# One layer: gated delta rule, spatial gating and gated feed-forward network

A Trainium2 kernel in Tile, and a series of changes to it. Each change is traced through the code, then its result is given.

The kernel runs one layer over 576 token columns: 64 columns of eight sampled sequences and 512 of a prompt. Most large products go through `fm`, which streams weight blocks through pool `wp`, splits them into high and low `F32R` parts to go with activations already split, and sums three partial products on `TE` into the two-slot `mmps` tiles of PSUM. The delta-rule part loops over four groups of two heads in pool `dp`: it convolves `pre` with four taps, inverts triangular blocks on 32-row pieces passed through DRAM, and carries the state `St` over four prompt chunks while the samples go through `ZT`. `S` and `V` evacuate PSUM and do the elementwise work, `G` clears and copies small tiles, and loads and stores are issued from `nc.sync` and `nc.gpsimd`. Tile derives all semaphores from the recorded reads and writes of each tile, and a slot passes on only when every access of its former tile is done.

## The inputs

The reference program's inputs, by name, type and shape:

~~~text
x_prompt: float32 [1, 512, 1024]
x_sample: float32 [8, 8, 1024]
state_delta: float32 [1, 8, 8, 128, 128]
state_conv: float32 [1, 8, 3, 3072]
norm_pre_mix: float32 [1, 1024]
w_in: float32 [1, 1024, 8208]
conv_w: float32 [1, 4, 3072]
a_log: float32 [1, 8]
dt_bias: float32 [1, 8]
delta_norm_w: float32 [1, 128]
sgu_ln_w: float32 [1, 1024]
sgu_ln_b: float32 [1, 1024]
w_spatial: float32 [1, 8, 128, 128]
b_spatial: float32 [1, 8, 128]
w_proj_a: float32 [1, 1024, 1024]
w_proj_b: float32 [1, 1024, 1024]
w_out: float32 [1, 1024, 1024]
norm_post_mix: float32 [1, 1024]
norm_pre_ffn: float32 [1, 1024]
w_ffn_in: float32 [1, 1024, 5632]
w_ffn_out: float32 [1, 2816, 1024]
norm_post_ffn: float32 [1, 1024]
~~~

## The kernel

This version passes the check below.

~~~python
from contextlib import ExitStack
import concourse.bass as bass
import concourse.tile as tile
from concourse import mybir
F32 = mybir.dt.float32
F32R = mybir.dt.float32r
AF = mybir.ActivationFunctionType
ALU = mybir.AluOpType
P = 128
D = 1024
KT = 8
NS = 64
NP = 512
T = NS + NP
HALF = T // 2
H = 8
DFF = 2816
FT = DFF // P
NB = 32
EPS = 1e-6
C_Q, C_K, C_V, C_Z, C_AB, C_U, C_VM, C_GA, C_GB = 0, 1024, 2048, 3072, 4096, 4112, 5136, 6160, 7184
CONSTS = ["ident", "ones", "triu", "mneg", "triu_s", "ones_s", "mneg_s", "tril_s", "seqm"]
def _host_consts():
    import numpy as np
    i = np.arange(P)
    s = np.arange(NS)
    same = (s[:, None] // 8) == (s[None, :] // 8)
    up = i[:, None] <= i[None, :]
    ups = same & (s[:, None] <= s[None, :])
    parts = {
        "ident": np.eye(P),
        "ones": np.ones((P, P)),
        "triu": up,
        "mneg": np.where(up, 0.0, -1e30),
        "triu_s": ups,
        "ones_s": same,
        "mneg_s": np.where(ups, 0.0, -1e30),
        "tril_s": ups.T,
        "seqm": (s[:, None] // 8) == np.arange(8)[None, :],
    }
    off, cols = {}, 0
    for n in CONSTS:
        off[n] = (cols, parts[n].shape)
        cols += parts[n].shape[1]
    out = np.zeros((P, cols), np.float32)
    for n in CONSTS:
        o, (r, c) = off[n]
        out[:r, o:o + c] = parts[n]
    return out, off
HOST_CONSTS, CONST_OFF = _host_consts()
def tcol(t):
    return (0, NS) if t == 0 else (NS + P * (t - 1), P)
def build(tc, I, O):
    with ExitStack() as ctx:
        _build(ctx, tc, I, O)
def _build(ctx, tc, I, O):
    nc = tc.nc
    V, S, G, TE = nc.vector, nc.scalar, nc.gpsimd, nc.tensor
    ld = nc.sync.dma_start
    st = nc.gpsimd.dma_start
    x_p, x_s = I["x_prompt"][0], I["x_sample"].rearrange("s t d -> (s t) d")
    w_in = I["w_in"][0]
    def pool(name, bufs, **kw):
        return tc.tile_pool(name=name, bufs=bufs, **kw)
    cst = ctx.enter_context(pool("cst", 1))
    wp = ctx.enter_context(pool("wp", 2))
    xk = ctx.enter_context(pool("xk", 2 * KT))
    mm = ctx.enter_context(pool("mm", 2, space=bass.MemoryType.PSUM))
    pg = ctx.enter_context(pool("pg", 4, space=bass.MemoryType.PSUM))
    dr = ctx.enter_context(pool("dr", 1, space=bass.MemoryType.DRAM))
    def mmt():
        return mm.tile([P, 2, 512], F32, name="mmps", tag="mmps")
    def bank():
        return pg.tile([P, 512], F32, name="bank", tag="bank")
    def tt(out, a, b, op):
        V.tensor_tensor(out=out, in0=a, in1=b, op=op)
    def stt(out, a, s, b, op0, op1):
        V.scalar_tensor_tensor(out=out, in0=a, scalar=s, in1=b, op0=op0, op1=op1)
    def ts(out, a, s1, op0, s2=None, op1=None):
        if op1 is None:
            V.tensor_scalar(out=out, in0=a, scalar1=s1, scalar2=None, op0=op0)
        else:
            V.tensor_scalar(out=out, in0=a, scalar1=s1, scalar2=s2, op0=op0, op1=op1)
    def act(out, a, f, scale=1.0, accum=None):
        S.activation(out=out, in_=a, func=f, scale=scale, accum_out=accum)
    def rsqrt(out, a, eps, tmp, root=None):
        ts(a, a, eps, ALU.add)
        act(out, a, AF.Sqrt)
        V.reciprocal(out=out, in_=out)
        tt(tmp, out, out, ALU.mult)
        tt(tmp, tmp, a, ALU.mult)
        ts(tmp, tmp, -0.5, ALU.mult, 1.5, ALU.add)
        tt(out, out, tmp, ALU.mult)
        if root is not None:
            tt(root, out, a, ALU.mult)
    con = cst.tile([P, HOST_CONSTS.shape[1]], F32, name="con")
    def c(n):
        o, (r, w) = CONST_OFF[n]
        return con[:r, o:o + w]
    ident = c("ident")
    ph0 = ExitStack()
    p0 = ph0.enter_context(pool("p0", 3))
    xt0 = {}
    for t in range(5):
        _, n = tcol(t)
        xt0[t] = p0.tile([P, D], F32, name=f"xt{t}", tag="xt")
        ld(out=xt0[t][:n], in_=x_s if t == 0 else x_p[(t - 1) * P:t * P])
        if t == 0:
            ld(out=con, in_=I["consts"])
    NROW = 121
    feat = p0.tile([P, P], F32, name="feat", bufs=1)
    st(out=feat[0:96], in_=I["conv_w"][0].rearrange("t (n f) -> (t n) f", f=P))
    for r0, nm in ((96, "norm_pre_mix"), (104, "norm_pre_ffn")):
        st(out=feat[r0:r0 + 8], in_=I[nm][0].rearrange("(n f) -> n f", f=P))
    st(out=feat[112:113], in_=I["delta_norm_w"])
    ps = bank()
    TE.transpose(ps[:, 0:113], feat[0:113], ident[0:113, 0:113])
    fcol = cst.tile([P, 113], F32, name="fcol")
    V.tensor_copy(fcol, ps[:, 0:113])
    def convc(tap, tile_i):
        return fcol[:, tap * 24 + tile_i:tap * 24 + tile_i + 1]
    def npm(k):
        return fcol[:, 96 + k:97 + k]
    def npf(k):
        return fcol[:, 104 + k:105 + k]
    dnw = fcol[:, 112:113]
    dtb = cst.tile([P, 2, H], F32, name="dtb")
    st(out=dtb[:, 0], in_=I["dt_bias"][0].partition_broadcast(P))
    st(out=dtb[:, 1], in_=I["a_log"][0].partition_broadcast(P))
    def norm_tile(src, n, junk, sm):
        ss = sm.tile([P, 4], F32, name="ss", tag="ss")
        act(junk[:n], src[:n], AF.Square, scale=1.0 / 32.0, accum=ss[:n, 0:1])
        rsqrt(ss[:n, 1:2], ss[:n, 0:1], EPS, ss[:n, 2:3])
        return ss[:, 1:2]
    def split_fm(src, t, hi, lo, wcol):
        o, n = tcol(t)
        for q in range(2):
            ps = bank()
            for j in range(4):
                k = 4 * q + j
                TE.transpose(ps[:, j * P:j * P + n], src[:n, k * P:(k + 1) * P], ident[:n, :n])
            for j in range(4):
                k = 4 * q + j
                act(hi[k][:, o:o + n], ps[:, j * P:j * P + n], AF.Copy, scale=wcol(k))
                stt(lo[k][:, o:o + n], ps[:, j * P:j * P + n], wcol(k), hi[k][:, o:o + n], ALU.mult, ALU.subtract)
    def fm_tiles(p, nm, tag, n=KT):
        hi = [p.tile([P, T], F32R, name=f"{nm}h{k}", tag=tag) for k in range(n)]
        lo = [p.tile([P, T], F32R, name=f"{nm}l{k}", tag=tag) for k in range(n)]
        return hi, lo
    xh, xl = fm_tiles(xk, "x", "xk")
    for t in range(5):
        _, n = tcol(t)
        junk = p0.tile([P, D], F32, name="junk", tag="junk", bufs=1)
        r = norm_tile(xt0[t], n, junk, p0)
        xs = p0.tile([P, D], F32, name="xs", tag="xs", bufs=2)
        ts(xs[:n], xt0[t][:n], r[:n], ALU.mult)
        split_fm(xs, t, xh, xl, npm)
    ph0.close()
    def wsplit(raw, hi, lo):
        S.copy(out=hi, in_=raw)
        tt(lo, raw, hi, ALU.subtract)
    def wunit(w, col, k0, nk):
        raw = wp.tile([P, KT, P], F32, name="wraw", tag="wraw", bufs=3)
        ld(out=raw[:, :nk], in_=w[k0 * P:(k0 + nk) * P, col:col + P].rearrange("(k p) m -> p k m", p=P))
        hi = wp.tile([P, KT, P], F32R, name="whi", tag="whi")
        lo = wp.tile([P, KT, P], F32R, name="wlo", tag="wlo")
        wsplit(raw[:, :nk], hi[:, :nk], lo[:, :nk])
        return hi, lo
    def fm(w, col, hi, lo, nk=KT):
        ps = mmt()
        for k0 in range(0, nk, KT):
            n = min(KT, nk - k0)
            wh, wl = wunit(w, col, k0, n)
            for j in range(n):
                k = k0 + j
                for i, (a, b) in enumerate(((wh, hi), (wh, lo), (wl, hi))):
                    for hf in range(2):
                        TE.matmul(ps[:, hf, :HALF], lhsT=a[:, j, :], rhs=b[k][:, hf * HALF:(hf + 1) * HALF],
                                  start=(k == 0 and i == 0), stop=(k == nk - 1 and i == 2))
        return ps
    def v2(t):
        return t.rearrange("p (a b) -> p a b", a=2)
    def split(src, hi, lo):
        S.copy(out=hi, in_=src)
        tt(lo, src, hi, ALU.subtract)
    gm = ExitStack()
    gv = gm.enter_context(pool("gv", 1, side="right"))
    vtm = gv.tile([P, 5, D], F32, name="vtm")
    wst = gv.tile([P, 8, P], F32, name="wst")
    wbt = gv.tile([NS, 8, NS], F32, name="wbt")
    bsp = gv.tile([P, 8, P], F32, name="bsp")
    st(out=bsp.rearrange("p g i -> p (g i)"),
       in_=I["b_spatial"].rearrange("l g i -> l (g i)")[0].partition_broadcast(P))
    ab = cst.tile([P, 5, 16], F32, name="ab")
    NV = 1040
    CH = ((0, 346), (346, 694), (694, 1040))
    pw = ExitStack()
    wv = pw.enter_context(pool("wv", 1))
    lnw = wv.tile([P, 2, D], F32, name="lnw")
    st(out=lnw[:, 0], in_=I["sgu_ln_w"][0].partition_broadcast(P))
    st(out=lnw[:, 1], in_=I["sgu_ln_b"][0].partition_broadcast(P))
    wvh, wvl = [], []
    for k in range(KT):
        raw = wv.tile([P, NV], F32, name="vraw", tag="vraw", bufs=2)
        ld(out=raw[:, 0:D], in_=w_in[k * P:(k + 1) * P, C_VM:C_VM + D])
        ld(out=raw[:, D:NV], in_=w_in[k * P:(k + 1) * P, C_AB:C_AB + 16])
        hi = wv.tile([P, NV], F32R, name=f"vh{k}")
        lo = wv.tile([P, NV], F32R, name=f"vl{k}")
        wsplit(raw, hi, lo)
        wvh.append(hi)
        wvl.append(lo)
    for t in range(5):
        o, n = tcol(t)
        pa, pb = mmt(), bank()
        outs = (pa[:, 0, :346], pa[:, 1, :348], pb[:, :346])
        for k in range(KT):
            for i, (a, b) in enumerate(((xh, wvh), (xh, wvl), (xl, wvh))):
                for (c0, c1), ps in zip(CH, outs):
                    TE.matmul(ps, lhsT=a[k][:, o:o + P], rhs=b[k][:, c0:c1],
                              start=(k == 0 and i == 0), stop=(k == KT - 1 and i == 2))
        vt = vtm[:n, t]
        act(vt[:, 0:346], pa[:n, 0, :346], AF.Gelu)
        act(vt[:, 346:694], pa[:n, 1, :348], AF.Gelu)
        act(vt[:, 694:1024], pb[:n, :330], AF.Gelu)
        V.tensor_copy(ab[:, t], pb[:, 330:346])
        bs = wv.tile([P, 2, 6], F32, name="bs", tag="bs", bufs=2)
        mv = wv.tile([P, 4], F32, name="mv", tag="mv", bufs=2)
        for q in range(2):
            V.bn_stats(out=bs[:n, q], in_=vt[:, q * 512:(q + 1) * 512])
        V.bn_aggr(out=mv[:n, 0:2], in_=bs[:n])
        rsqrt(mv[:n, 2:3], mv[:n, 1:2], 1e-5, mv[:n, 3:4])
        ts(vt, vt, mv[:n, 0:1], ALU.subtract, mv[:n, 2:3], ALU.mult)
        tt(vt, vt, lnw[:n, 0], ALU.mult)
        tt(vt, vt, lnw[:n, 1], ALU.add)
        if t == 0:
            st(out=O["cv_s"].rearrange("l s t d -> (l s t) d"), in_=vt)
        if t == 4:
            st(out=O["cv_p"][0, 0], in_=vt)
    wsn = wv.tile([P, 8, P], F32, name="wsn")
    st(out=wsn, in_=I["w_spatial"][0].rearrange("g i j -> i g j"))
    wbn = wv.tile([NS, 8, 8], F32, name="wbn")
    for s in range(8):
        st(out=wbn[s * 8:(s + 1) * 8], in_=I["w_spatial"][0, :, 0:8, 0:8].rearrange("g i j -> i g j"))
    wbe = wv.tile([NS, 8, NS], F32, name="wbe")
    for g in range(8):
        tt(wbe[:, g].rearrange("p (s j) -> p s j", j=8), wbn[:, g].unsqueeze(1).broadcast_to([NS, 8, 8]),
           c("tril_s").rearrange("p (s j) -> p s j", j=8), ALU.mult)
    for q in range(2):
        ps = bank()
        for j in range(4):
            TE.transpose(ps[:, j * P:(j + 1) * P], wsn[:, 4 * q + j], ident)
        tt(wst[:, 4 * q:4 * q + 4], ps.rearrange("p (a b) -> p a b", b=P),
           c("triu").unsqueeze(1).broadcast_to([P, 4, P]), ALU.mult)
    ps = bank()
    for g in range(8):
        TE.transpose(ps[:NS, g * NS:(g + 1) * NS], wbe[:, g], ident[:NS, :NS])
    V.tensor_copy(wbt, ps[:NS].rearrange("p (a b) -> p a b", b=NS))
    pw.close()
    okc = ExitStack()
    ok = okc.enter_context(pool("ok", 17))
    def okt(nm, dt=F32):
        return ok.tile([P, T], dt, name=nm, tag="ok")
    gat = cst.tile([P, 12, 5, H], F32, name="gat")
    X, E1, Z, Z2, GL, BETA, GC, EGN, EKD, SSK, SSQ, SSO = (gat[:, i] for i in range(12))
    a_, b_ = ab[:, :, 0:H], ab[:, :, H:16]
    def bc5(x):
        return x.unsqueeze(1).broadcast_to([P, 5, H])
    tt(X, a_, bc5(dtb[:, 0]), ALU.add)
    stt(E1, X, -1.0, X, ALU.mult, ALU.max)
    act(E1, E1, AF.Exp, scale=-1.0)
    ts(Z, E1, 2.0, ALU.add)
    V.reciprocal(out=Z, in_=Z)
    tt(Z, Z, E1, ALU.mult)
    tt(Z2, Z, Z, ALU.mult)
    ts(GL, Z2, 1.0 / 17.0, ALU.mult, 1.0 / 15.0, ALU.add)
    for q in (13, 11, 9, 7, 5, 3, 1):
        tt(GL, GL, Z2, ALU.mult)
        ts(GL, GL, 1.0 / q, ALU.add)
    tt(GL, GL, Z, ALU.mult)
    ts(X, X, 0.0, ALU.max)
    stt(GL, GL, 2.0, X, ALU.mult, ALU.add)
    act(dtb[:, 1], dtb[:, 1], AF.Exp)
    stt(GL, GL, -1.0, bc5(dtb[:, 1]), ALU.mult, ALU.mult)
    act(BETA, b_, AF.Exp, scale=-1.0)
    ts(BETA, BETA, 1.0, ALU.add)
    V.reciprocal(out=BETA, in_=BETA)
    G.memset(gat[:, 6:12], 1.0)
    gm_s = cst.tile([NS, 8, H], F32, name="gm_s")
    tt(gm_s, GL[:NS, 0].unsqueeze(1).broadcast_to([NS, 8, H]), c("seqm").unsqueeze(2).broadcast_to([NS, 8, H]),
       ALU.mult)
    ps = bank()
    gp = GL[:, 1:5].rearrange("p t h -> p (t h)")
    TE.matmul(ps[:, 0:32], lhsT=c("triu"), rhs=gp, start=True, stop=True)
    TE.matmul(ps[:NS, 32:40], lhsT=c("triu_s"), rhs=GL[:NS, 0], start=True, stop=True)
    TE.matmul(ps[:, 64:96], lhsT=c("ones"), rhs=gp, start=True, stop=True)
    TE.matmul(ps[:NS, 96:104], lhsT=c("ones_s"), rhs=GL[:NS, 0], start=True, stop=True)
    TE.matmul(ps[:, 128:192], lhsT=c("ones")[:NS], rhs=gm_s.rearrange("p s h -> p (s h)"), start=True, stop=True)
    GCp = GC[:, 1:5].rearrange("p t h -> p (t h)")
    EKp = EKD[:, 1:5].rearrange("p t h -> p (t h)")
    V.tensor_copy(GCp, ps[:, 0:32])
    V.tensor_copy(GC[:NS, 0], ps[:NS, 32:40])
    tt(EKp, ps[:, 64:96], GCp, ALU.subtract)
    tt(EKD[:NS, 0], ps[:NS, 96:104], GC[:NS, 0], ALU.subtract)
    EGL = cst.tile([P, 4, H], F32, name="egl")
    EGS = cst.tile([P, 8, H], F32, name="egs")
    act(EGL.rearrange("p t h -> p (t h)"), ps[:, 64:96], AF.Exp)
    act(EGS.rearrange("p t h -> p (t h)"), ps[:, 128:192], AF.Exp)
    act(EKp, EKp, AF.Exp)
    act(EKD[:NS, 0], EKD[:NS, 0], AF.Exp)
    act(EGN, GC, AF.Exp)
    ts(EGN, EGN, -1.0, ALU.mult)
    ps = bank()
    TE.transpose(ps[:40, 0:P], GC.rearrange("p t h -> p (t h)"), ident)
    gcT = cst.tile([40, P], F32, name="gcT")
    V.tensor_copy(gcT, ps[:40, 0:P])
    gcd = dr.tile([H, T], F32, name="gcd")
    for t in range(5):
        o, n = tcol(t)
        st(out=gcd[:, o:o + n], in_=gcT[t * 8:(t + 1) * 8, :n])
    def scr(p, nm, bufs=2, dt=F32):
        return p.tile([P, T], dt, name=nm, tag=nm, bufs=bufs)
    gu = ExitStack()
    up = gu.enter_context(pool("up", 2))
    obh, obl = [], []
    pss = None
    for g in range(8):
        psu = fm(w_in, C_U + g * P, xh, xl)
        ug = scr(up, "ug")
        act(v2(ug), psu[:, :, :HALF], AF.Gelu)
        pm = bank()
        for cc in range(4):
            TE.matmul(pm[:, cc * P:(cc + 1) * P], lhsT=vtm[:, 1 + cc, g * P:(g + 1) * P], rhs=wst[:, g],
                      start=True, stop=True)
        pss = bank()
        TE.matmul(pss[:, :NS], lhsT=vtm[:NS, 0, g * P:(g + 1) * P], rhs=wbt[:, g], start=True, stop=True)
        mx = scr(up, "mx")
        tt(mx[:, NS:].rearrange("p (a b) -> p a b", b=P), pm.rearrange("p (a b) -> p a b", b=P),
           bsp[:, g].unsqueeze(1).broadcast_to([P, 4, P]), ALU.add)
        tt(mx[:, :NS].rearrange("p (a b) -> p a b", b=8), pss[:, :NS].rearrange("p (a b) -> p a b", b=8),
           bsp[:, g, 0:8].unsqueeze(1).broadcast_to([P, 8, 8]), ALU.add)
        tt(mx, mx, ug, ALU.mult)
        hi, lo = okt(f"obh{g}", F32R), okt(f"obl{g}", F32R)
        split(mx, hi, lo)
        obh.append(hi)
        obl.append(lo)
    gm.close()
    pbd = dr.tile([KT, P, T], F32, name="pbd")
    gad = dr.tile([KT, P, T], F32, name="gad")
    pgd = dr.tile([KT, P, T], F32, name="pgd")
    for m in range(KT):
        ps = fm(I["w_proj_b"][0], m * P, obh, obl)
        pbt = scr(up, "ug")
        act(v2(pbt), ps[:, :, :HALF], AF.Copy)
        st(out=pbd[m], in_=pbt)
    gu.close()
    gd = ExitStack()
    dp = gd.enter_context(pool("dp", 1))
    def dt_(shape, nm, bufs=1, dt=F32):
        return dp.tile(shape, dt, name=nm, tag=nm, bufs=bufs)
    sct = dt_([P, 24, 24], "sct")
    for q in range(3):
        scn = dt_([24, D], "we", 1)
        st(out=scn, in_=I["state_conv"][0].rearrange("s r f -> (s r) f")[:, q * D:(q + 1) * D])
        ps = bank()
        for j in range(8):
            TE.transpose(ps[:, j * 24:(j + 1) * 24], scn[:, j * P:(j + 1) * P], ident[:24, :24])
        V.tensor_copy(sct[:, q * 8:(q + 1) * 8], ps[:, 0:192].rearrange("p (a b) -> p a b", b=24))
    XT2 = [dt_([P, 8, P], f"XT{i}") for i in range(2)]
    XS2 = [dt_([NS, 2, NS], f"XS{i}") for i in range(2)]
    XH = dt_([P, 8, NS], "XH")
    ZT = dt_([P, 8, P], "ZT")
    for z in XT2 + XS2 + [XH, ZT]:
        G.memset(z, 0.0)
    oF = [None] * H
    sel = lambda a, h0: a[:, :, h0:h0 + 2]
    for gr in range(4):
        h0 = 2 * gr
        F = {}
        for part in (1, 2, 0):
            psc = bank()
            for hh in range(2):
                ti = part * 8 + h0 + hh
                ps = fm(w_in, ti * P, xh, xl)
                pre = dt_([P, 611], "pre", 2)
                G.memset(pre[:, 0:3], 0.0)
                sv = pre[:, 515:603].rearrange("p (s e) -> p s e", e=11)
                G.tensor_copy(sv[:, :, 0:3], sct[:, ti].rearrange("p (s e) -> p s e", e=3))
                S.copy(out=sv[:, :, 3:11], in_=ps[:, 0, :NS].rearrange("p (s e) -> p s e", e=8))
                S.copy(out=pre[:, 3:227], in_=ps[:, 0, NS:HALF])
                S.copy(out=pre[:, 227:515], in_=ps[:, 1, :HALF])
                lv = dt_([P, 27], "lv", 2)
                G.tensor_copy(lv.rearrange("p (q e) -> p q e", e=3),
                              pre[:, 512:611].rearrange("p (q e) -> p q e", e=11)[:, :, 0:3])
                TE.transpose(psc[:27, hh * P:(hh + 1) * P], lv, ident)
                acc = dt_([P, 603], "acc", 2)
                act(acc[:, 0:600], pre[:, 0:600], AF.Copy, scale=convc(0, ti))
                for tap in range(1, 4):
                    stt(acc[:, 0:600], pre[:, tap:tap + 600], convc(tap, ti), acc[:, 0:600], ALU.mult, ALU.add)
                f = okt(f"f{part}_{h0 + hh}")
                act(f[:, NS:], acc[:, 0:512], AF.Silu)
                act(f[:, :NS].rearrange("p (s e) -> p s e", e=8),
                    acc[:, 515:603].rearrange("p (s e) -> p s e", e=11)[:, :, 0:8], AF.Silu)
                F[part, hh] = f
            csn = dt_([27, 256], "csn", 2)
            V.tensor_copy(csn, psc[:27, 0:256])
            f0 = part * D + h0 * P
            st(out=O["sc_p"][0, 0][:, f0:f0 + 256], in_=csn[0:3])
            st(out=O["sc_s"][0].rearrange("s r f -> (s r) f")[:, f0:f0 + 256], in_=csn[3:27])
        sms = bank()
        jk = lambda: dt_([P, P], "jk", 2)
        for hh in range(2):
            TE.transpose(sms[:NS, hh * P:(hh + 1) * P], F[1, hh][:, :NS], ident)
        for hh in range(2):
            TE.transpose(sms[:NS, 256 + hh * P:256 + (hh + 1) * P], F[2, hh][:, :NS], ident)
        for hh in range(2):
            TE.matmul(sms[NS:P, hh * P:(hh + 1) * P], lhsT=F[0, hh][:, :NS], rhs=ident, start=True, stop=True)
        for hh in range(2):
            act(jk()[:NS], sms[:NS, hh * P:(hh + 1) * P], AF.Square, accum=SSK[:NS, 0, h0 + hh:h0 + hh + 1])
            act(jk()[NS:P], sms[NS:P, hh * P:(hh + 1) * P], AF.Square, accum=SSQ[NS:P, 0, h0 + hh:h0 + hh + 1])
        Kd, Vp = {}, {}
        tpk, tpv = {}, {}
        for hh in range(2):
            h = h0 + hh
            tp = bank()
            for cc in range(4):
                TE.transpose(tp[:, cc * P:(cc + 1) * P], F[1, hh][:, NS + cc * P:NS + (cc + 1) * P], ident)
            for cc in range(4):
                act(jk(), tp[:, cc * P:(cc + 1) * P], AF.Square, accum=SSK[:, 1 + cc, h:h + 1])
            Kd[hh] = dt_([P, 4, P], "Kd", 2)
            tt(Kd[hh], tp.rearrange("p (a b) -> p a b", b=P), EKD[:, 1:5, h:h + 1].broadcast_to([P, 4, P]), ALU.mult)
            tq = bank()
            for cc in range(4):
                TE.transpose(tq[:, cc * P:(cc + 1) * P], F[0, hh][:, NS + cc * P:NS + (cc + 1) * P], ident)
            for cc in range(4):
                act(jk(), tq[:, cc * P:(cc + 1) * P], AF.Square, accum=SSQ[:, 1 + cc, h:h + 1])
        sm = dt_([P, 16, 5, 2], "sm", 2)
        IRK, CC, FQ, SCL, TMP = (sm[:, i] for i in range(5))
        SS = sm[:, 6:16].rearrange("p a t h -> p (a t h)")
        SSv = SS[:, 0:20].rearrange("p (a t h) -> p a t h", a=2, h=2)
        RSv = SS[:, 20:40].rearrange("p (a t h) -> p a t h", a=2, h=2)
        V.tensor_copy(SSv[:, 0], sel(SSK, h0))
        V.tensor_copy(SSv[:, 1], sel(SSQ, h0))
        rsqrt(SS[:, 20:40], SS[:, 0:20], EPS, SS[:, 40:60], SS[:, 60:80])
        RK, RQ = RSv[:, 0], RSv[:, 1]
        V.tensor_copy(IRK, SS[:, 60:70].rearrange("p (t h) -> p t h", h=2))
        V.tensor_copy(FQ, RQ)
        tt(CC, RK, RK, ALU.mult)
        tt(CC, CC, sel(BETA, h0), ALU.mult)
        ts(FQ, FQ, P ** -0.5, ALU.mult)
        Kds = dt_([NS, 2, P], "Kds", 2)
        Vps = dt_([NS, 2, P], "Vps", 2)
        sk = sms[:NS].rearrange("p (a b) -> p a b", b=P)
        tt(Kds, sk[:, 0:2], EKD[:NS, 0, h0:h0 + 2].unsqueeze(2).broadcast_to([NS, 2, P]), ALU.mult)
        tt(Vps, sk[:, 2:4], IRK[:NS, 0].unsqueeze(2).broadcast_to([NS, 2, P]), ALU.mult)
        for hh in range(2):
            tv = bank()
            for cc in range(4):
                TE.transpose(tv[:, cc * P:(cc + 1) * P], F[2, hh][:, NS + cc * P:NS + (cc + 1) * P], ident)
            Vp[hh] = dt_([P, 4, P], "Vp", 2)
            tt(Vp[hh], tv.rearrange("p (a b) -> p a b", b=P), IRK[:, 1:5, hh:hh + 1].broadcast_to([P, 4, P]), ALU.mult)
        at = dt_([P, 2, 4, P], "at")
        ats = dt_([NS, 2, NS], "ats")
        an, ans = {}, dt_([NS, 2, NS], "ans", 2)
        pgs = bank()
        for hh in range(2):
            TE.matmul(pgs[:NS, hh * NS:(hh + 1) * NS], lhsT=F[1, hh][:, :NS], rhs=F[1, hh][:, :NS], start=True, stop=True)
            TE.matmul(pgs[:NS, P + hh * NS:P + (hh + 1) * NS], lhsT=F[1, hh][:, :NS], rhs=F[0, hh][:, :NS], start=True,
                      stop=True)
        for hh in range(2):
            h = h0 + hh
            gcr = dt_([P, T], "gcr", 2)
            st(out=gcr, in_=gcd[h].partition_broadcast(P))
            de = dt_([P, T], "de", 2)
            stt(de[:NS, :NS], gcr[:NS, :NS], GC[:NS, 0, h:h + 1], c("mneg_s"), ALU.subtract, ALU.min)
            for cc in range(4):
                cs = slice(NS + cc * P, NS + (cc + 1) * P)
                stt(de[:, cs], gcr[:, cs], GC[:, 1 + cc, h:h + 1], c("mneg"), ALU.subtract, ALU.min)
            act(de[:NS, :NS], de[:NS, :NS], AF.Exp)
            act(de[:, NS:], de[:, NS:], AF.Exp)
            act(gcr, gcr, AF.Exp)
            pk = bank()
            for cc in range(4):
                cs = slice(NS + cc * P, NS + (cc + 1) * P)
                TE.matmul(pk[:, cc * P:(cc + 1) * P], lhsT=F[1, hh][:, cs], rhs=F[1, hh][:, cs], start=True, stop=True)
            for cc in range(4):
                cs = slice(NS + cc * P, NS + (cc + 1) * P)
                stt(at[:, hh, cc], pk[:, cc * P:(cc + 1) * P], CC[:, 1 + cc, hh:hh + 1], de[:, cs], ALU.mult, ALU.mult)
            stt(ats[:, hh], pgs[:NS, hh * NS:(hh + 1) * NS], CC[:NS, 0, hh:hh + 1], de[:NS, :NS], ALU.mult, ALU.mult)
            pq = bank()
            for cc in range(4):
                cs = slice(NS + cc * P, NS + (cc + 1) * P)
                TE.matmul(pq[:, cc * P:(cc + 1) * P], lhsT=F[1, hh][:, cs], rhs=F[0, hh][:, cs], start=True, stop=True)
            an[hh] = dt_([P, NP], "an", 2)
            tt(an[hh], pq, de[:, NS:], ALU.mult)
            tt(ans[:, hh], pgs[:NS, P + hh * NS:P + (hh + 1) * NS], de[:NS, :NS], ALU.mult)
            tt(F[0, hh], F[0, hh], gcr, ALU.mult)
        d1 = dr.tile([36, NB, NB], F32, name=f"d1_{gr}")
        d2 = dr.tile([2, 36, NB, NB], F32, name=f"d2_{gr}")
        atv = at.rearrange("p h c i -> p (h c) i")
        for b in range(4):
            st(out=d1[b * 8:(b + 1) * 8].rearrange("m j i -> j m i"), in_=atv[b * NB:(b + 1) * NB, :, b * NB:(b + 1) * NB])
        for b in range(2):
            st(out=d1[32 + 2 * b:34 + 2 * b].rearrange("m j i -> j m i"),
               in_=ats[b * NB:(b + 1) * NB, :, b * NB:(b + 1) * NB])
        ae = dt_([36, NB, NB], "ae")
        st(out=ae, in_=d1)
        xe = dt_([36, NB, NB], "xe")
        V.memset(xe, 0.0)
        V.memset(xe.rearrange("p a b -> p (a b)")[:, 0::NB + 1], 1.0)
        for j in range(NB - 1):
            n, m = NB - 1 - j, j + 1
            tm = dt_([36, 256], "tm")
            tmv = tm[:, :n * m].rearrange("p (a b) -> p a b", b=m)
            tt(tmv, ae[:, j, j + 1:].unsqueeze(2).broadcast_to([36, n, m]),
               xe[:, j, :m].unsqueeze(1).broadcast_to([36, n, m]), ALU.mult)
            tt(xe[:, j + 1:, :m], xe[:, j + 1:, :m], tmv, ALU.subtract)
        xr = dt_([36, NB, NB], "ae")
        V.tensor_copy(xr, xe.rearrange("p i c -> p c i"))
        st(out=d2[0], in_=xe)
        st(out=d2[1], in_=xr)
        XT, XS = XT2[gr % 2], XS2[gr % 2]
        for b in range(4):
            bs_ = slice(b * NB, (b + 1) * NB)
            st(out=XT[bs_, :, bs_], in_=d2[1, b * 8:(b + 1) * 8].rearrange("m c i -> c m i"))
        for b in range(2):
            bs_ = slice(b * NB, (b + 1) * NB)
            st(out=XS[bs_, :, bs_], in_=d2[1, 32 + 2 * b:34 + 2 * b].rearrange("m c i -> c m i"))
            st(out=XH[bs_, :, bs_], in_=d2[0, b * 8:(b + 1) * 8].rearrange("m i c -> i m c"))
        st(out=XH[64:96, :, 0:NB], in_=d2[0, 16:24].rearrange("m i c -> i m c"))
        pp = bank().rearrange("p (m c) -> p m c", c=NB)
        for r in (0, 64):
            for m in range(8):
                TE.matmul(pp[r + 32:r + 64, m], lhsT=atv[r:r + 32, m, r + 32:r + 64], rhs=XH[r:r + 32, m, 0:NB],
                          start=True, stop=True)
        p1 = dt_([P, 8, NB], "p1")
        for r in (32, 96):
            S.copy(out=p1[r:r + 32], in_=pp[r:r + 32, 0:8])
        pq = bank().rearrange("p (m c) -> p m c", c=NB)
        for r in (0, 64):
            for m in range(8):
                TE.matmul(pq[r:r + 32, m], lhsT=p1[r + 32:r + 64, m], rhs=XT[r + 32:r + 64, m, r + 32:r + 64],
                          start=True, stop=True)
        for m in range(8):
            TE.matmul(pq[32:64, m], lhsT=XT[32:64, m, 32:64], rhs=p1[32:64, m], start=True, stop=True)
        for r in (0, 64):
            ts(XT[r:r + 32, :, r + 32:r + 64], pq[r:r + 32, 0:8], -1.0, ALU.mult)
        ts(XH[32:64, :, 0:NB], pq[32:64, 0:8], -1.0, ALU.mult)
        pp = bank().rearrange("p (m c) -> p m c", c=NS)
        for m in range(8):
            TE.matmul(pp[64:P, m], lhsT=atv[0:64, m, 64:P], rhs=XH[0:64, m], start=True, stop=True)
        p2 = dt_([P, 8, NS], "p2")
        S.copy(out=p2[64:P], in_=pp[64:P])
        pq = bank().rearrange("p (m c) -> p m c", c=NS)
        for m in range(8):
            TE.matmul(pq[0:64, m], lhsT=p2[64:P, m], rhs=XT[64:P, m, 64:P], start=True, stop=True)
        ts(XT[0:64, :, 64:P], pq[0:64], -1.0, ALU.mult)
        oR = [dt_([P, 4, P], "oR", 2) for _ in range(2)]
        oS = dt_([P, 2, P], "oS", 1)
        for hh in range(2):
            h = h0 + hh
            Si = dt_([P, 8, P], "Si", 2)
            ld(out=Si, in_=I["state_delta"][0, :, h].rearrange("s k v -> k s v"))
            zf = ZT.rearrange("p s c -> p (s c)")
            for o_, f in ((0, F[1, hh]), (NS, F[0, hh])):
                src = f[:, :NS].rearrange("p (s e) -> p s e", e=8)
                for s in range(8):
                    G.tensor_copy(ZT[:, s, o_ + 8 * s:o_ + 8 * s + 8], src[:, s])
            ps = bank()
            for s in range(8):
                TE.matmul(ps[:, 0:P], lhsT=ZT[:, s], rhs=Si[:, s], start=(s == 0), stop=(s == 7))
            Rs = dt_([NS, P], "Rs", 1)
            stt(Rs, ps[:NS, 0:P], EGN[:NS, 0, h:h + 1], Vps[:, hh], ALU.mult, ALU.add)
            qs = dt_([P, P], "qs", 1)
            S.copy(out=qs[NS:P], in_=ps[NS:P, 0:P])
            ps = bank()
            TE.matmul(ps[:NS, 0:P], lhsT=XS[:, hh], rhs=Rs, start=True, stop=True)
            w2 = dt_([NS, P], "w2s", 1)
            ts(w2, ps[:NS, 0:P], CC[:NS, 0, hh:hh + 1], ALU.mult)
            we = dt_([NS, 8, P], "we", 1)
            tt(we, w2.unsqueeze(1).broadcast_to([NS, 8, P]), c("seqm").unsqueeze(2).broadcast_to([NS, 8, P]), ALU.mult)
            po = bank()
            TE.matmul(po[NS:P, 0:P], lhsT=ans[:, hh], rhs=w2, start=True, stop=True)
            tt(oS[NS:P, hh], po[NS:P, 0:P], qs[NS:P], ALU.add)
            act(jk()[NS:P], oS[NS:P, hh], AF.Square, accum=SSO[NS:P, 0, h:h + 1])
            for q in range(2):
                ps = bank()
                TE.matmul(ps, lhsT=Kds[:, hh], rhs=we[:, 4 * q:4 * q + 4].rearrange("p s v -> p (s v)"), start=True, stop=True)
                for s in range(4):
                    sq = 4 * q + s
                    stt(Si[:, sq], Si[:, sq], EGS[:, sq, h:h + 1], ps[:, s * P:(s + 1) * P], ALU.mult, ALU.add)
            st(out=O["sd_s"][0, :, h].rearrange("s k v -> k s v"), in_=Si)
        St = None
        for cc in range(4):
            cs = slice(NS + cc * P, NS + (cc + 1) * P)
            Rw = {}
            pA = bank()
            if cc == 0:
                for hh in range(2):
                    Rw[hh] = Vp[hh][:, 0]
            else:
                for hh in range(2):
                    TE.matmul(pA[:, hh * P:(hh + 1) * P], lhsT=F[1, hh][:, cs], rhs=St[:, hh], start=True, stop=True)
                R = dt_([P, 2, P], "R", 2)
                for hh in range(2):
                    stt(R[:, hh], pA[:, hh * P:(hh + 1) * P], EGN[:, 1 + cc, h0 + hh:h0 + hh + 1], Vp[hh][:, cc],
                        ALU.mult, ALU.add)
                    Rw[hh] = R[:, hh]
            for hh in range(2):
                TE.matmul(pA[:, 256 + hh * P:256 + (hh + 1) * P], lhsT=XT[:, hh * 4 + cc], rhs=Rw[hh], start=True, stop=True)
            w2 = dt_([P, 2, P], "w2", 2)
            for hh in range(2):
                act(w2[:, hh], pA[:, 256 + hh * P:256 + (hh + 1) * P], AF.Copy, scale=CC[:, 1 + cc, hh:hh + 1])
            pB = bank()
            for hh in range(2):
                TE.matmul(pB[:, 256 + hh * P:256 + (hh + 1) * P], lhsT=Kd[hh][:, cc], rhs=w2[:, hh], start=True, stop=True)
            pO = bank()
            for hh in range(2):
                o_ = pO[:, hh * P:(hh + 1) * P]
                if cc:
                    TE.matmul(o_, lhsT=F[0, hh][:, cs], rhs=St[:, hh], start=True, stop=False)
                TE.matmul(o_, lhsT=an[hh][:, cc * P:(cc + 1) * P], rhs=w2[:, hh], start=(cc == 0), stop=True)
            Sn = dt_([P, 2, P], "St", 2)
            if cc == 0:
                V.tensor_copy(Sn.rearrange("p a b -> p (a b)"), pB[:, 256:512])
            else:
                for hh in range(2):
                    stt(Sn[:, hh], St[:, hh], EGL[:, cc, h0 + hh:h0 + hh + 1], pB[:, 256 + hh * P:256 + (hh + 1) * P],
                        ALU.mult, ALU.add)
            St = Sn
            for hh in range(2):
                act(jk(), pO[:, hh * P:(hh + 1) * P], AF.Square, accum=SSO[:, 1 + cc, h0 + hh:h0 + hh + 1])
                S.copy(out=oR[hh][:, cc], in_=pO[:, hh * P:(hh + 1) * P])
        st(out=O["sd_p"][0, 0, h0:h0 + 2].rearrange("h k v -> k h v"), in_=St)
        tt(SCL, FQ, FQ, ALU.mult)
        tt(SCL, SCL, sel(SSO, h0), ALU.mult)
        ts(SCL, SCL, 1.0 / P, ALU.mult)
        V.tensor_copy(TMP, SCL)
        rsqrt(SCL, TMP, EPS, sm[:, 5])
        tt(SCL, SCL, FQ, ALU.mult)
        tt(oS[NS:P], oS[NS:P], SCL[NS:P, 0].unsqueeze(2).broadcast_to([NS, 2, P]), ALU.mult)
        for hh in range(2):
            oF[h0 + hh] = okt(f"oF{h0 + hh}")
        ps = bank()
        for hh in range(2):
            TE.transpose(ps[:, hh * NS:(hh + 1) * NS], oS[NS:P, hh], ident[NS:P, NS:P])
        for hh in range(2):
            act(oF[h0 + hh][:, :NS], ps[:, hh * NS:(hh + 1) * NS], AF.Copy, scale=dnw)
        for hh in range(2):
            tt(oR[hh], oR[hh], SCL[:, 1:5, hh:hh + 1].broadcast_to([P, 4, P]), ALU.mult)
            ps = bank()
            for cc in range(4):
                TE.transpose(ps[:, cc * P:(cc + 1) * P], oR[hh][:, cc], ident)
            act(oF[h0 + hh][:, NS:], ps, AF.Copy, scale=dnw)
    for m in range(KT):
        pbt = dt_([P, T], "gcr", 2)
        st(out=pbt, in_=pbd[m])
        ps = fm(w_in, C_GB + m * P, xh, xl)
        sg = dt_([P, T], "de", 2)
        act(v2(sg), ps[:, :, :HALF], AF.Sigmoid)
        tt(sg, sg, pbt, ALU.mult)
        st(out=pgd[m], in_=sg)
    for m in range(KT):
        ps = fm(w_in, C_GA + m * P, xh, xl)
        sg = dt_([P, T], "de", 2)
        act(v2(sg), ps[:, :, :HALF], AF.Sigmoid)
        st(out=gad[m], in_=sg)
    oah, oal = [], []
    for h in range(H):
        ps = fm(w_in, C_Z + h * P, xh, xl)
        sg = dt_([P, T], "de", 2)
        act(v2(sg), ps[:, :, :HALF], AF.Silu)
        tt(sg, sg, oF[h], ALU.mult)
        hi, lo = okt(f"oah{h}", F32R), okt(f"oal{h}", F32R)
        split(sg, hi, lo)
        oah.append(hi)
        oal.append(lo)
    gd.close()
    mg = ExitStack()
    gt = mg.enter_context(pool("g2", 2))
    mh, ml = fm_tiles(xk, "m", "xk")
    for m in range(KT):
        ga, pb_ = scr(gt, "ga"), scr(gt, "pb")
        ld(out=ga, in_=gad[m])
        ld(out=pb_, in_=pgd[m])
        ps = fm(I["w_proj_a"][0], m * P, oah, oal)
        tt(v2(ga), ps[:, :, :HALF], v2(ga), ALU.mult)
        tt(ga, ga, pb_, ALU.add)
        split(ga, mh[m], ml[m])
    mg.close()
    x1p = ctx.enter_context(pool("x1p", 1, side="right"))
    x1 = x1p.tile([P, 5, D], F32, name="x1")
    wo = ExitStack()
    wop = wo.enter_context(pool("wop", 1, side="right"))
    npx = wop.tile([P, D], F32, name="npx")
    st(out=npx, in_=I["norm_post_mix"][0].partition_broadcast(P))
    woh, wol = [], []
    for k in range(KT):
        raw = wp.tile([P, KT, P], F32, name="wraw", tag="wraw", bufs=3).rearrange("p k m -> p (k m)")
        ld(out=raw, in_=I["w_out"][0, k * P:(k + 1) * P])
        hi = wop.tile([P, D], F32R, name=f"oh{k}")
        lo = wop.tile([P, D], F32R, name=f"ol{k}")
        wsplit(raw, hi, lo)
        woh.append(hi)
        wol.append(lo)
    hh_, hl_ = fm_tiles(ok, "h", "ok")
    for t in range(5):
        o, n = tcol(t)
        xt = wop.tile([P, D], F32, name="xr", tag="xr", bufs=2)
        ld(out=xt[:n], in_=x_s if t == 0 else x_p[(t - 1) * P:t * P])
        ps = mmt()
        for k in range(KT):
            for i, (a, b) in enumerate(((mh, woh), (mh, wol), (ml, woh))):
                for q in range(2):
                    TE.matmul(ps[:, q], lhsT=a[k][:, o:o + P], rhs=b[k][:, q * 512:(q + 1) * 512],
                              start=(k == 0 and i == 0), stop=(k == KT - 1 and i == 2))
        psf = ps.rearrange("p a b -> p (a b)")
        r = norm_tile(psf, n, x1[:, t], wop)
        stt(x1[:n, t], psf[:n], r[:n], npx[:n], ALU.mult, ALU.mult)
        tt(x1[:n, t], x1[:n, t], xt[:n], ALU.add)
        r = norm_tile(x1[:, t], n, xt, wop)
        ts(xt[:n], x1[:n, t], r[:n], ALU.mult)
        split_fm(xt, t, hh_, hl_, npf)
    wo.close()
    fp = ctx.enter_context(pool("fp", 2, side="right"))
    ah = [(xk if k < 16 else fp).tile([P, T], F32R, name=f"ah{k}", tag="xk" if k < 16 else f"ah{k}",
                                      bufs=16 if k < 16 else 1) for k in range(FT)]
    al = [fp.tile([P, T], F32R, name=f"al{k}", tag=f"al{k}", bufs=1) for k in range(FT)]
    wfi = I["w_ffn_in"][0]
    for m in range(FT):
        psg = fm(wfi, m * P, hh_, hl_)
        sg = scr(fp, "fsg", 2)
        act(v2(sg), psg[:, :, :HALF], AF.Silu)
        psu = fm(wfi, DFF + m * P, hh_, hl_)
        tt(v2(sg), psu[:, :, :HALF], v2(sg), ALU.mult)
        split(sg, ah[m], al[m])
    okc.close()
    gt = ctx.enter_context(pool("gt", 2))
    ytm = gt.tile([P, 5, D], F32, name="ytm", bufs=1)
    nfx = gt.tile([P, D], F32, name="nfx", bufs=1)
    st(out=nfx, in_=I["norm_post_ffn"][0].partition_broadcast(P))
    ssy = gt.tile([P, 5, 8], F32, name="ssy", bufs=1)
    G.memset(ssy, 1.0)
    for m in range(KT):
        ps = fm(I["w_ffn_out"][0], m * P, ah, al, nk=FT)
        yf = scr(gt, "yf", 2)
        act(v2(yf), ps[:, :, :HALF], AF.Copy)
        pt = bank()
        for cc in range(4):
            TE.transpose(pt[:, cc * P:(cc + 1) * P], yf[:, NS + cc * P:NS + (cc + 1) * P], ident)
        for cc in range(4):
            act(scr(gt, "jy", 1)[:, :P], pt[:, cc * P:(cc + 1) * P], AF.Square, scale=1.0 / 32.0,
                accum=ssy[:, 1 + cc, m:m + 1])
        ms = slice(m * P, (m + 1) * P)
        tt(ytm[:, 1:5, ms], pt.rearrange("p (a b) -> p a b", b=P), nfx[:, ms].unsqueeze(1).broadcast_to([P, 4, P]),
           ALU.mult)
        pt = bank()
        TE.transpose(pt[:NS, 0:P], yf[:, :NS], ident)
        act(scr(gt, "jy", 1)[:NS, :P], pt[:NS, 0:P], AF.Square, scale=1.0 / 32.0, accum=ssy[:NS, 0, m:m + 1])
        tt(ytm[:NS, 0, ms], pt[:NS, 0:P], nfx[:NS, ms], ALU.mult)
    ry = gt.tile([P, 5], F32, name="ry", bufs=1)
    rs_ = gt.tile([P, 2, 5], F32, name="rs_", bufs=1)
    V.tensor_reduce(out=rs_[:, 0], in_=ssy, axis=mybir.AxisListType.X, op=ALU.add)
    rsqrt(ry, rs_[:, 0], EPS, rs_[:, 1])
    for t in range(5):
        _, n = tcol(t)
        stt(x1[:n, t], ytm[:n, t], ry[:n, t:t + 1], x1[:n, t], ALU.mult, ALU.add)
        out = O["y_s"].rearrange("s t d -> (s t) d") if t == 0 else O["y_p"][0, (t - 1) * P:t * P]
        ld(out=out, in_=x1[:n, t])
_INS = ["x_prompt", "x_sample", "state_delta", "state_conv", "norm_pre_mix", "w_in", "conv_w", "a_log", "dt_bias",
        "delta_norm_w", "sgu_ln_w", "sgu_ln_b", "w_spatial", "b_spatial", "w_proj_a", "w_proj_b", "w_out",
        "norm_post_mix", "norm_pre_ffn", "w_ffn_in", "w_ffn_out", "norm_post_ffn"]
_OUTS = {"y_p": (1, 512, 1024), "y_s": (8, 8, 1024), "sd_p": (1, 1, 8, 128, 128), "sc_p": (1, 1, 3, 3072),
         "cv_p": (1, 1, 128, 1024), "sd_s": (1, 8, 8, 128, 128), "sc_s": (1, 8, 3, 3072), "cv_s": (1, 8, 8, 1024)}
def kernel(**inputs):
    import numpy as np
    import concourse.bacc as bacc
    from concourse.bass_utils import run_bass_kernel_spmd
    nc = bacc.Bacc("TRN2", target_bir_lowering=False, num_devices=1)
    arrays, I, O = {}, {}, {}
    for name in _INS:
        arrays[name] = np.ascontiguousarray(inputs[name])
    arrays["consts"] = HOST_CONSTS
    for name, a in arrays.items():
        I[name] = nc.dram_tensor(name, a.shape, mybir.dt.from_np(a.dtype), kind="ExternalInput").ap()
    for name, shape in _OUTS.items():
        O[name] = nc.dram_tensor("out_" + name, shape, F32, kind="ExternalOutput").ap()
    with tile.TileContext(nc) as tc:
        build(tc, I, O)
    r = run_bass_kernel_spmd(nc, [arrays], core_ids=[0])
    return tuple(r.results[0]["out_" + n] for n in _OUTS)
~~~

## The check

Each version is built for the chip and then run in the instruction-level simulator with its race detector on. The run must end, and the outputs must be finite and agree with the reference within bounds. A version can fail by a data race (a PSUM bank conflict among them), a semaphore race, a deadlock, NaN or inf, wrong values, a read of memory that it has not written, or a refusal by the build. The simulator fills memory that was never written with NaN and refuses most reads of bytes that still belong to an earlier tile. Tile gives a tile its slot at its first write; tiles of one tag take their slots in the order in which the code first writes them, while other ready work may be reordered; a deadlock over slots is found when the kernel is built.

## Change 1, to the kernel above

~~~diff
--- before.py
+++ after.py
@@ -368,8 +368,9 @@
     XT2 = [dt_([P, 8, P], f"XT{i}") for i in range(2)]
     XS2 = [dt_([NS, 2, NS], f"XS{i}") for i in range(2)]
     XH = dt_([P, 8, NS], "XH")
-    ZT = dt_([P, 8, P], "ZT")
-    for z in XT2 + XS2 + [XH, ZT]:
+    ZT = dt_([P, 8 * 136], "ZT")
+    PRE = [dt_([P, 611], f"pre{i}") for i in range(2)]
+    for z in XT2 + XS2 + [XH, ZT] + [p_[:, 0:3] for p_ in PRE]:
         G.memset(z, 0.0)
     oF = [None] * H
     sel = lambda a, h0: a[:, :, h0:h0 + 2]
@@ -381,10 +382,9 @@
             for hh in range(2):
                 ti = part * 8 + h0 + hh
                 ps = fm(w_in, ti * P, xh, xl)
-                pre = dt_([P, 611], "pre", 2)
-                G.memset(pre[:, 0:3], 0.0)
+                pre = PRE[ti % 2]
                 sv = pre[:, 515:603].rearrange("p (s e) -> p s e", e=11)
-                G.tensor_copy(sv[:, :, 0:3], sct[:, ti].rearrange("p (s e) -> p s e", e=3))
+                V.tensor_copy(sv[:, :, 0:3], sct[:, ti].rearrange("p (s e) -> p s e", e=3))
                 S.copy(out=sv[:, :, 3:11], in_=ps[:, 0, :NS].rearrange("p (s e) -> p s e", e=8))
                 S.copy(out=pre[:, 3:227], in_=ps[:, 0, NS:HALF])
                 S.copy(out=pre[:, 227:515], in_=ps[:, 1, :HALF])
@@ -560,14 +560,12 @@
             h = h0 + hh
             Si = dt_([P, 8, P], "Si", 2)
             ld(out=Si, in_=I["state_delta"][0, :, h].rearrange("s k v -> k s v"))
-            zf = ZT.rearrange("p s c -> p (s c)")
+            zv = ZT.rearrange("p (s c) -> p s c", c=136)
             for o_, f in ((0, F[1, hh]), (NS, F[0, hh])):
-                src = f[:, :NS].rearrange("p (s e) -> p s e", e=8)
-                for s in range(8):
-                    G.tensor_copy(ZT[:, s, o_ + 8 * s:o_ + 8 * s + 8], src[:, s])
+                V.tensor_copy(zv[:, :, o_:o_ + 8], f[:, :NS].rearrange("p (s e) -> p s e", e=8))
             ps = bank()
             for s in range(8):
-                TE.matmul(ps[:, 0:P], lhsT=ZT[:, s], rhs=Si[:, s], start=(s == 0), stop=(s == 7))
+                TE.matmul(ps[:, 0:P], lhsT=ZT[:, s * P:(s + 1) * P], rhs=Si[:, s], start=(s == 0), stop=(s == 7))
             Rs = dt_([NS, P], "Rs", 1)
             stt(Rs, ps[:NS, 0:P], EGN[:NS, 0, h:h + 1], Vps[:, hh], ALU.mult, ALU.add)
             qs = dt_([P, P], "qs", 1)
~~~

The change makes `ZT` a flat tile of `8 * 136` columns filled through a strided view, replaces rotating `pre` with two persistent `PRE` tiles zeroed once, and moves two copies to `V`. Two things are to be checked: whether each `ZT[:, s * P:(s + 1) * P]` holds only sequence `s`'s columns and zeros, and whether `PRE[ti % 2][:, 0:3]` stays zero across every reuse.

`zv` places element `(s, c)` of `ZT` at flat column `136 * s + c`. The copy writes `c = o_ + e`, with `o_` 0 or 64 and `e` from 0 to 7, which is column `128 * s + 8 * s + o_ + e`. Inside `ZT[:, s * P:(s + 1) * P]` the offset `8 * s + o_ + e` is at most 56 + 64 + 7 = 127. Sequence `s` therefore lands in its own slice only, and the highest column that the copy writes is 1023. Every head rewrites these same columns, so all the others keep the zeros of `G.memset(z, 0.0)`. Tile orders each rewrite behind the matmuls that read the former contents.

`h0` is even, so `ti % 2` equals `hh` and each `PRE` tile is used 12 times. The later writes to it cover columns 3 to 226, 227 to 514 and, through `sv`, 515 to 602. None touches columns 0 to 2, so the one memset serves every use. The last tap reads columns 3 to 602 and `lv` ends at 602, so the unwritten columns 603 to 610 are never read.

Verdict: it passes the check.

Result: the version passed the check.

## Change 2, on top of change 1

~~~diff
--- before.py
+++ after.py
@@ -382,9 +382,10 @@
             for hh in range(2):
                 ti = part * 8 + h0 + hh
                 ps = fm(w_in, ti * P, xh, xl)
-                pre = PRE[ti % 2]
+                pre = dt_([P, 611], "pre", 2)
+                G.memset(pre[:, 0:3], 0.0)
                 sv = pre[:, 515:603].rearrange("p (s e) -> p s e", e=11)
-                V.tensor_copy(sv[:, :, 0:3], sct[:, ti].rearrange("p (s e) -> p s e", e=3))
+                G.tensor_copy(sv[:, :, 0:3], sct[:, ti].rearrange("p (s e) -> p s e", e=3))
                 S.copy(out=sv[:, :, 3:11], in_=ps[:, 0, :NS].rearrange("p (s e) -> p s e", e=8))
                 S.copy(out=pre[:, 3:227], in_=ps[:, 0, NS:HALF])
                 S.copy(out=pre[:, 227:515], in_=ps[:, 1, :HALF])
~~~

The change returns the convolution input to a rotating two-slot `pre` tile with its own `G.memset` and `G.tensor_copy`, while the `PRE` tiles and their one-time zeroing stay. Two things are to be checked: whether `dp`, holding both `PRE` and the `pre` slots, fits in SBUF beside the other open pools, and whether every column of `pre` that is read is written first.

`PRE` already holds two `[P, 611]` tiles in `dp`, each 2,444 bytes per partition, or 2,464 padded to 32. The tag `pre` with two slots adds 4,928 bytes. Summed over its tags, `dp` in the version it starts from takes 100,928 bytes, `PRE` included, so it now asks for 105,856.

Open beside it are `cst` with 7,040, `wp` with seven blocks of 4,096 (28,672), `xk` with 16 tiles of 2,304 (36,864) and `ok` with 17 of them (39,168), in all 111,744. The Trainium skill, "SBUF — State Buffer", leaves about 208 KiB usable per partition on trn2, which is 212,992 bytes. That leaves about 101,248, and `dp` exceeds it by about 4,608.

In `pre`, `G.memset` writes columns 0 to 2, two `S.copy` lines write 3 to 514, and the two copies through `sv` write 515 to 602. The taps and `lv` read nothing beyond 602, so this place holds. Pool `dp` still cannot be placed, and the build stops.

Verdict: the build refuses it.

Result: the version was refused by the build.

~~~text
ValueError: Not enough space for pool "dp" with 103.375 kb per partition, max_allocated=0 in MemoryType.SB. There was 98.71875 kb per partition left
  Pool allocated at kernel.py:357
  line 787, in kernel: build(tc, I, O)
  line 54, in build: with ExitStack() as ctx:
~~~

## Change 3, to the kernel above

This one passes the check and is taken as given; later changes start from it.

~~~diff
--- before.py
+++ after.py
@@ -83,16 +83,10 @@
             V.tensor_scalar(out=out, in0=a, scalar1=s1, scalar2=s2, op0=op0, op1=op1)
     def act(out, a, f, scale=1.0, accum=None):
         S.activation(out=out, in_=a, func=f, scale=scale, accum_out=accum)
-    def rsqrt(out, a, eps, tmp, root=None):
-        ts(a, a, eps, ALU.add)
-        act(out, a, AF.Sqrt)
+    def rsqrt(out, a, eps):
+        ts(out, a, eps, ALU.add)
+        act(out, out, AF.Sqrt)
         V.reciprocal(out=out, in_=out)
-        tt(tmp, out, out, ALU.mult)
-        tt(tmp, tmp, a, ALU.mult)
-        ts(tmp, tmp, -0.5, ALU.mult, 1.5, ALU.add)
-        tt(out, out, tmp, ALU.mult)
-        if root is not None:
-            tt(root, out, a, ALU.mult)
     con = cst.tile([P, HOST_CONSTS.shape[1]], F32, name="con")
     def c(n):
         o, (r, w) = CONST_OFF[n]
@@ -128,9 +122,9 @@
     st(out=dtb[:, 0], in_=I["dt_bias"][0].partition_broadcast(P))
     st(out=dtb[:, 1], in_=I["a_log"][0].partition_broadcast(P))
     def norm_tile(src, n, junk, sm):
-        ss = sm.tile([P, 4], F32, name="ss", tag="ss")
+        ss = sm.tile([P, 2], F32, name="ss", tag="ss")
         act(junk[:n], src[:n], AF.Square, scale=1.0 / 32.0, accum=ss[:n, 0:1])
-        rsqrt(ss[:n, 1:2], ss[:n, 0:1], EPS, ss[:n, 2:3])
+        rsqrt(ss[:n, 1:2], ss[:n, 0:1], EPS)
         return ss[:, 1:2]
     def split_fm(src, t, hi, lo, wcol):
         o, n = tcol(t)
@@ -228,7 +222,7 @@
         for q in range(2):
             V.bn_stats(out=bs[:n, q], in_=vt[:, q * 512:(q + 1) * 512])
         V.bn_aggr(out=mv[:n, 0:2], in_=bs[:n])
-        rsqrt(mv[:n, 2:3], mv[:n, 1:2], 1e-5, mv[:n, 3:4])
+        rsqrt(mv[:n, 2:3], mv[:n, 1:2], 1e-5)
         ts(vt, vt, mv[:n, 0:1], ALU.subtract, mv[:n, 2:3], ALU.mult)
         tt(vt, vt, lnw[:n, 0], ALU.mult)
         tt(vt, vt, lnw[:n, 1], ALU.add)
@@ -433,19 +427,13 @@
                 TE.transpose(tq[:, cc * P:(cc + 1) * P], F[0, hh][:, NS + cc * P:NS + (cc + 1) * P], ident)
             for cc in range(4):
                 act(jk(), tq[:, cc * P:(cc + 1) * P], AF.Square, accum=SSQ[:, 1 + cc, h:h + 1])
-        sm = dt_([P, 16, 5, 2], "sm", 2)
+        sm = dt_([P, 6, 5, 2], "sm", 2)
         IRK, CC, FQ, SCL, TMP = (sm[:, i] for i in range(5))
-        SS = sm[:, 6:16].rearrange("p a t h -> p (a t h)")
-        SSv = SS[:, 0:20].rearrange("p (a t h) -> p a t h", a=2, h=2)
-        RSv = SS[:, 20:40].rearrange("p (a t h) -> p a t h", a=2, h=2)
-        V.tensor_copy(SSv[:, 0], sel(SSK, h0))
-        V.tensor_copy(SSv[:, 1], sel(SSQ, h0))
-        rsqrt(SS[:, 20:40], SS[:, 0:20], EPS, SS[:, 40:60], SS[:, 60:80])
-        RK, RQ = RSv[:, 0], RSv[:, 1]
-        V.tensor_copy(IRK, SS[:, 60:70].rearrange("p (t h) -> p t h", h=2))
-        V.tensor_copy(FQ, RQ)
-        tt(CC, RK, RK, ALU.mult)
+        ts(TMP, sel(SSK, h0), EPS, ALU.add)
+        V.reciprocal(out=CC, in_=TMP)
         tt(CC, CC, sel(BETA, h0), ALU.mult)
+        act(IRK, TMP, AF.Sqrt)
+        rsqrt(FQ, sel(SSQ, h0), EPS)
         ts(FQ, FQ, P ** -0.5, ALU.mult)
         Kds = dt_([NS, 2, P], "Kds", 2)
         Vps = dt_([NS, 2, P], "Vps", 2)
@@ -634,8 +622,7 @@
         tt(SCL, FQ, FQ, ALU.mult)
         tt(SCL, SCL, sel(SSO, h0), ALU.mult)
         ts(SCL, SCL, 1.0 / P, ALU.mult)
-        V.tensor_copy(TMP, SCL)
-        rsqrt(SCL, TMP, EPS, sm[:, 5])
+        rsqrt(SCL, SCL, EPS)
         tt(SCL, SCL, FQ, ALU.mult)
         tt(oS[NS:P], oS[NS:P], SCL[NS:P, 0].unsqueeze(2).broadcast_to([NS, 2, P]), ALU.mult)
         for hh in range(2):
@@ -758,9 +745,8 @@
         act(scr(gt, "jy", 1)[:NS, :P], pt[:NS, 0:P], AF.Square, scale=1.0 / 32.0, accum=ssy[:NS, 0, m:m + 1])
         tt(ytm[:NS, 0, ms], pt[:NS, 0:P], nfx[:NS, ms], ALU.mult)
     ry = gt.tile([P, 5], F32, name="ry", bufs=1)
-    rs_ = gt.tile([P, 2, 5], F32, name="rs_", bufs=1)
-    V.tensor_reduce(out=rs_[:, 0], in_=ssy, axis=mybir.AxisListType.X, op=ALU.add)
-    rsqrt(ry, rs_[:, 0], EPS, rs_[:, 1])
+    V.tensor_reduce(out=ry, in_=ssy, axis=mybir.AxisListType.X, op=ALU.add)
+    rsqrt(ry, ry, EPS)
     for t in range(5):
         _, n = tcol(t)
         stt(x1[:n, t], ytm[:n, t], ry[:n, t:t + 1], x1[:n, t], ALU.mult, ALU.add)
~~~

## Change 4, on top of change 3

~~~diff
--- before.py
+++ after.py
@@ -662,8 +662,7 @@
         oah.append(hi)
         oal.append(lo)
     gd.close()
-    mg = ExitStack()
-    gt = mg.enter_context(pool("g2", 2))
+    gt = ctx.enter_context(pool("g2", 2))
     mh, ml = fm_tiles(xk, "m", "xk")
     for m in range(KT):
         ga, pb_ = scr(gt, "ga"), scr(gt, "pb")
@@ -673,7 +672,6 @@
         tt(v2(ga), ps[:, :, :HALF], v2(ga), ALU.mult)
         tt(ga, ga, pb_, ALU.add)
         split(ga, mh[m], ml[m])
-    mg.close()
     x1p = ctx.enter_context(pool("x1p", 1, side="right"))
     x1 = x1p.tile([P, 5, D], F32, name="x1")
     wo = ExitStack()
~~~

The change enters pool `g2` on `ctx` instead of `mg` and drops `mg.close()`, so `g2` stays open until the build ends. Two things are to be checked: whether `okc.close()` may release `ok` while the later-opened `g2` is still open, and whether `g2` fits in SBUF beside `x1p`, `wop` and the other pools open then.

`okc.close()` stands after the loop over `FT`, whereas `wop` is entered before that loop and closed by `wo.close()`. Between those two lines `fm_tiles(ok, "h", "ok")` still fills 16 slots of `ok`. `wop` must therefore be placed while `ok` and `g2` are both open, and how `ok` leaves from beneath `g2` is a later matter that cannot change the space here.

`wop` holds `npx` with 4,096 bytes per partition, sixteen `oh` and `ol` tiles of 4,096, two `xr` slots of 4,096 and `ss` padded to 32, together 77,856. Already open are `cst` with 7,040, `wp` with 28,672, `xk` with 36,864, `ok` with 39,168 and `x1p` with 20,480. `g2` keeps two `ga` and two `pb` slots of 2,304, another 9,216, for a sum of 141,440.

A partition offers about 208 KiB, 212,992 bytes, and `side="right"` only chooses an end of that same space. The roughly 71,552 bytes left are about 6,304 too few, so `wop` has no place and the build stops.

Verdict: the build refuses it.

Result: the version was refused by the build.

~~~text
ValueError: Not enough space for pool "wop" with 76.03125 kb per partition, max_allocated=0 in MemoryType.SB. There was 69.71875 kb per partition left
  Pool allocated at kernel.py:678
  line 772, in kernel: build(tc, I, O)
  line 54, in build: with ExitStack() as ctx:
~~~
